# A change to a kernel

A Trainium2 kernel in Tile. Each change is traced through the code before it is run; then its result is given, and at the end why.

## The inputs

From the reference program:

~~~python
D_MODEL = 1024
BATCH = 1
SEQ = 512
DEPTH = 2
HEAD_DIM = 64
EPS = 1e-6
LRU_WIDTH = D_MODEL // 2
LRU_BLOCKS = 8
LRU_BLOCK = LRU_WIDTH // LRU_BLOCKS
LRU_CONV = 4
LRU_C = 8.0
SB_HEADS = 8
SB_WIDTH = SB_HEADS * HEAD_DIM
Q_BLOCK = 128
N_EVEN_SPLITS = 5
SWA_HEADS = D_MODEL // HEAD_DIM
SWA_KV_HEADS = 4
SWA_GROUP = SWA_HEADS // SWA_KV_HEADS
WINDOW = 128
D_FF = 2816
FFN_CONV = 3
N_EVEN = (DEPTH + 1) // 2
N_ODD = DEPTH // 2
N_A_LAYERS = DEPTH // 2
N_B_LAYERS = DEPTH - N_A_LAYERS
DIFF_HEADS = D_MODEL // (2 * HEAD_DIM)
DIL_GROUPS = ((128, 1), (512, 4), (2048, 16))
N_GROUPS = len(DIL_GROUPS)
DIL_HEADS = D_MODEL // HEAD_DIM
D_FF_2 = 4 * D_MODEL
ROPE_THETA = 10000.0
BLOCK = 128
LAM_STD = 0.1
_drawn_inputs = setup_inputs
def setup_inputs(seed=0):
    out = dict(first_inputs(seed))
    for name, value in second_inputs(seed + 1).items():
        if name != "x":
            out[name + "_2"] = value
    return out
def setup_inputs(seed=0):
    import zlib
    import numpy as np
    out = dict(_drawn_inputs(seed))
    spreads = {}
    factors = {'norm_mix_g': 6.274,
     'norm_ffn_g': 5.214,
     'ev_ba': 8.0,
     'ev_bx': 8.0,
     'ev_qn_g': 8.0,
     'ev_kn_g': 8.0,
     'od_qn_g': 8.0,
     'od_kn_g': 8.0,
     'od_sinks': 4.042,
     'ffn_conv_b': 6.882,
     'a_norm_2': 2.862,
     'a_q_gain_2': 5.462,
     'a_k_gain_2': 5.428,
     'a_lam_q1_2': 5.415,
     'a_lam_k1_2': 4.597,
     'a_sub_gain_2': 4.603,
     'kv_norm_2': 8.0,
     'kv_k_gain_2': 8.0,
     'b_norm_2': 8.0,
     'b_q_gain_2': 8.0,
     'm_norm_2': 2.729,
     'a_lam_q2_2': 3.791,
     'a_lam_k2_2': 2.979}
    for name, (base, spread) in spreads.items():
        noise = np.random.default_rng([zlib.crc32(name.encode()), seed]).standard_normal(out[name].shape)
        drawn = base * np.exp(spread * noise) if base else spread * noise
        out[name] = __import__('jax').numpy.asarray(drawn.astype(out[name].dtype))
    for name, factor in factors.items():
        out[name] = (out[name] * factor).astype(out[name].dtype)
    return out
~~~

## The kernel

This version passes the check below. Parts that the changes do not touch are left out, as marked.

~~~python
import heapq
import math
import numpy as np
import concourse.bass as bass
import concourse.tile as tile
from concourse import mybir
from concourse._compat import with_exitstack
F32 = mybir.dt.float32
F32R = mybir.dt.float32r
AF = mybir.ActivationFunctionType
ALU = mybir.AluOpType
AX = mybir.AxisListType
P = 128
S = 512
D = 1024
KC = 8
# ... lines 17 to 181 left out
def body(ctx, tc, I, out, upto=8):
# ... lines 183 to 189 left out
    psp = ctx.enter_context(tc.tile_pool(name="ps", bufs=8, space=bass.MemoryType.PSUM))
# ... lines 191 to 199 left out
    def big(dt=F32, shape=(P, 2, S)):
        return mk("a", shape, dt)
    def tmp(n=S):
# ... lines 203 to 205 left out
    def bank():
        cnt[0] += 1
        return psp.tile([P, S], F32, tag="b", name=f"b{cnt[0]}")
# ... lines 209 to 255 left out
    def mm(cost, *args, lat=0.0):
        def go():
            for o, l, r, st, sp in args:
                T.matmul(o, l, r, start=st, stop=sp)
        return Op("T", cost, go, lat=lat)
# ... lines 261 to 265 left out
    def fr(n):
        return n / 2400 + 0.0133
    fr_ = fr
# ... lines 269 to 272 left out
    xt = const("x", (P, KC, S))
# ... lines 274 to 278 left out
    mcaus = const("mcaus", (P, S))
# ... lines 280 to 320 left out
    class Unit:
        def __init__(s, key, src, shape, gain):
            s.key, s.src, s.shape, s.gain, s.at = key, src, shape, gain, len(plan)
            s.ready, s.left, s.hi, s.lo = ev(), 2, [None, None], [None, None]
        def w(s, k, cols):
            kc, m = s.shape
            h, k = divmod(k, kc // 2)
            o = k * m
            return s.hi[h][:, o + cols.start : o + cols.stop], s.lo[h][:, o + cols.start : o + cols.stop]
# ... lines 330 to 341 left out
    def load(u, h):
        raw, u.hi[h], u.lo[h] = big(shape=(P, 1024)), big(F32R, (P, 1024)), big(F32R, (P, 1024))
        yield dma(raw, u.src[:, h * 1024 : h * 1024 + 1024], 0.5)
        soon = lambda: P_SOON if u.at <= taken[0] + 1 else P_W
        if u.gain is None:
            yield acopy(u.hi[h], raw, prio=soon())
            yield tt(u.lo[h], raw, u.hi[h].bitcast(F32), ALU.subtract, prio=soon())
        else:
            for k in range(4):
                sl, g = slice(k * 256, k * 256 + 256), u.gain[:, 4 * h + k : 4 * h + k + 1]
                yield act(u.hi[h][:, sl], raw[:, sl], AF.Identity, scale=g, prio=soon())
                yield stt(u.lo[h][:, sl], raw[:, sl], g, u.hi[h][:, sl].bitcast(F32), ALU.mult, ALU.subtract, prio=soon())
# ... lines 354 to 364 left out
    class Fm:
        def __init__(s):
            s.n, s.hi, s.lo, s.ready = 0, [], [], []
        def grow(s):
            s.n += 1
            s.hi.append(big(F32R))
            s.lo.append(big(F32R))
            s.ready += [[ev(), ev()] for _ in range(2)]
        def h(s, k):
            return s.hi[k // 2][:, k % 2, :]
        def l(s, k):
            return s.lo[k // 2][:, k % 2, :]
        def free(s):
            put("a", 2 * s.n)
    def fm(n):
        yield ("a", n)
        x = Fm()
        for _ in range(n // 2):
            x.grow()
        return x
    HALF = (slice(0, 256), slice(256, 512))
    def mm3(ps, whi, wlo, hh, hl, first, last):
        n = size(hh)
        return mm(3 * fr(n), (ps, whi, hh, first, False), (ps, whi, hl, False, False), (ps, wlo, hh, False, last))
    kind_of = {}
    ANY = ("pj", "ps", "po")
    def getps(*kinds):
        kinds = kinds or ("pj",)
        kind = next((n for n in kinds if fl.free[n] > 0), kinds[0])
        yield (kind, 1)
        b = bank()
        kind_of[id(b)] = (kind, b)
        return b
    def putps(b):
        put(kind_of.pop(id(b))[0])
    def wt(u, k, j):
        return u.w(k, slice(j * P, (j + 1) * P))
    def proj_fm(u, j, x, ks, k0=0, sl=slice(0, S), kinds=()):
        ps = yield from getps(*kinds)
        for n, k in enumerate(ks):
            for hf in range(2):
                if sl.start < HALF[hf].stop and sl.stop > HALF[hf].start:
                    yield x.ready[k0 + k][hf]
            yield mm3(ps[:, sl], *wt(u, k, j), x.h(k0 + k)[:, sl], x.l(k0 + k)[:, sl], n == 0, n == len(ks) - 1)
        return ps
    def proj_fm_halves(keys, x, then):
        pss, us = [], []
        for hf in range(2):
            sl = HALF[hf]
            for i in range(len(keys)):
                if hf == 0:
                    us.append((yield from take(keys[i])))
                    for j in range(2):
                        pss.append((yield from getps(*ANY)))
                for k in range(8):
                    yield x.ready[k][hf]
                    for j in range(2):
                        yield mm3(pss[2 * i + j][:, sl], *wt(us[i], k, j), x.h(k)[:, sl], x.l(k)[:, sl], k == 0, k == 7)
                if hf == 1:
                    us[i].free()
                    then(i, pss[2 * i : 2 * i + 2])
    def zeros(ps, r):
        return mm(fr(S), (ps, zr, r, True, False))
    def units_k(x, u, release=False):
        yield from u.begin()
        w = yield from take(u.key)
        pss = []
        for tp in range(2):
            pss.append((yield from getps(*ANY)))
        for k in range(8):
            for tp in range(2):
                yield x.ready[k][tp]
                if k == 0:
                    yield zeros(pss[tp], x.h(0))
                for t in range(2):
                    o = pss[tp][:, t * 256 : (t + 1) * 256]
                    tok = slice((2 * tp + t) * P, (2 * tp + t + 1) * P)
                    hh, hl = x.h(k)[:, tok], x.l(k)[:, tok]
                    wh, wl = w.w(k, slice(0, 256))
                    yield mm(3 * fr(256), (o, hh, wh, False, False), (o, hh, wl, False, False), (o, hl, wh, False, k == 7 and t == 1))
            if release and k % 2:
                put("a", 2)
        w.free()
# ... lines 448 to 455 stand in the diff
            for k in range(8):
                yield x.ready[k][tpair]
                hh, hl = x.h(k)[:, tok], x.l(k)[:, tok]
                wh, wl = u.w(k, slice(0, 256))
                yield mm(3 * fr(256), (o, hh, wh, k == 0, False), (o, hh, wl, False, False), (o, hl, wh, False, k == 7))
        return ps
    def rsqrt(y, s, w1, w2, scale=1.0):
        yield [act(w1, s, AF.Ln, bias=eps[:], scale=scale), ts(w2, s, -0.5 * scale, -0.5 * EPS, ALU.mult, ALU.add)]
        yield act(y, w1, AF.Exp, scale=-0.5)
        yield tt(w1, y, w2, ALU.mult)
        yield tt(w1, w1, y, ALU.mult)
        yield stt(y, w1, 1.5, y, ALU.add, ALU.mult)
    def xnorm(hf, xready, r, rdone):
        sl = HALF[hf]
        yield ("t", 2)
        acc, q = tmp(256), tmp(S)
        for k in range(KC):
            yield xready[k][hf]
            if k == 0:
                yield act(acc, xs[k][:, sl], AF.Square)
            else:
                qq = q[:, (k % 2) * 256 : (k % 2) * 256 + 256]
                yield act(qq, xs[k][:, sl], AF.Square)
                yield tt(acc, acc, qq, ALU.add)
        yield ("pt", 1)
        ps = bank()
        yield mm(f4(256), (ps[:, :256], ones, acc, True, True), lat=LAT)
        yield from rsqrt(r[:, sl], ps[:, :256], q[:, :256], q[:, 256:])
        put("pt")
        put("t", 2)
        rdone.set()
    def xnorm_all(xready, rdone):
        yield ("t", 3)
        acc, q = tmp(), [tmp(), tmp()]
        dst = lambda k: q[k % 2] if k else acc
        for k in range(KC):
            yield xready[k][0]
            ops = [act(dst(k), xs[k], AF.Square)]
            if k > 1:
                ops.append(tt(acc, acc, dst(k - 1), ALU.add))
            yield ops
        yield tt(acc, acc, dst(KC - 1), ALU.add)
        yield ("pt", 1)
        ps = bank()
        yield mm(f4(S), (ps, ones, acc, True, True), lat=LAT)
        yield from rsqrt(rstd, ps, q[0], q[1])
        put("pt")
        put("t", 3)
        rdone.set()
    def h_chunk(x, k, hf, r, g, sh=None):
        sl = HALF[hf]
        yield ("t", 1)
        t = tmp(256)
        hi, lo = x.h(k)[:, sl], x.l(k)[:, sl]
        yield stt(t, xs[k][:, sl], g[:, k : k + 1], r[:, sl], ALU.mult, ALU.mult)
        if sh is None:
            yield acopy(hi, t)
            yield tt(lo, t, hi.bitcast(F32), ALU.subtract, prio=P_LO2 if hf else P_LO)
        else:
            yield act(hi, t, AF.Identity, bias=sh[:, k : k + 1])
            yield stt(lo, t, sh[:, k : k + 1], hi.bitcast(F32), ALU.add, ALU.subtract, prio=P_LO2 if hf else P_LO)
        put("t")
        x.ready[k][hf].set()
    rstd = const("rstd", (P, S))
    def norm_h(x, hf, xready, g, sh=None, pre=None):
        done = ev()
        spawn(xnorm(hf, xready, rstd, done), P_SECOND if hf else P_CRIT)
        yield done
        if pre is not None:
            yield pre
        for k in range(KC):
            spawn(h_chunk(x, k, hf, rstd, g, sh), P_SECOND if hf else P_CRIT)
    class Input:
        def __init__(s, g, sh=None, pre=None, special=None):
            s.begun, s.special, s.args = ev(), special, (g, sh, pre)
            after_[0] = s
        def begin(s):
            s.xready = xr_[0]
            spawn(s.go(), P_CRIT)
        def go(s):
# ... lines 536 to 546 left out
    def residual(ps, m, sl, g, done, perm=False):
# ... lines 548 to 556 left out
    def add_proj(u, x, k0, g, j0=0, nj=None, perm=False):
        kc, m = u.shape
        for j in range(m // P):
            ps = yield from proj_fm(u, j, x, range(kc), k0)
            spawn(residual(ps, j0 + j, slice(0, S), g, ev(), perm), P_FIN)
        u.free()
    def add_half(u, hf, x, k0, g, ready=None, j0=0, perm=False, kinds=()):
        kc, m = u.shape
        for j in range(m // P):
            ps = yield from proj_fm(u, j, x, range(kc), k0, HALF[hf], kinds)
            spawn(residual(ps, j0 + j, HALF[hf], g, ev() if ready is None else ready[j0 + j][hf], perm), P_CRIT)
    def add_both(us, hf, g, ready, perm=False):
        sl = slice(0, S) if hf is None else HALF[hf]
        hs = range(2) if hf is None else (hf,)
        for m0 in range(0, KC, 2):
            pss = []
            for i, (u, x, k0) in enumerate(us):
                kc = u.shape[0]
                for j in range(2):
                    if i == 0:
                        last = us[-1][1]
                        pss.append((yield from getps(*(ANY if last.n and all(last.ready[-1][h].done for h in hs) else ()))))
                    for k in range(kc):
                        for h in hs:
                            yield x.ready[k0 + k][h]
                        yield mm3(pss[j][:, sl], *wt(u, k, m0 + j), x.h(k0 + k)[:, sl], x.l(k0 + k)[:, sl],
                                  i == 0 and k == 0, i == len(us) - 1 and k == kc - 1)
# ... lines 584 to 586 left out
    def add_last(us, g):
        r = xr_[0] = new_ready()
        after_[0].begin()
        for hf in range(2):
            yield from add_both(us, hf, g, r)
        for u, _, _ in us:
            u.free()
    def add_last2(wide, pair, g):
        r = xr_[0] = new_ready()
        after_[0].begin()
        for hf in range(2):
            sl = HALF[hf]
            for i, (u, x, k0, j0) in enumerate(pair):
# ... lines 600 to 604 left out
                for ja in range(0, nj, step):
# ... lines 606 to 608 left out
                    for n, (v, k, jj, kk, y) in enumerate(ops):
                        for j in range(step):
                            if n == 0:
                                pss.append((yield from getps(*ANY)))
# ... lines 613 to 658 left out
    def ada_rows(raws, o):
        yield ("pt", 1)
        ps = bank()
        yield mm(2.0, *[(ps[k % 4 * 32 : k % 4 * 32 + 32, :], silu32[:, k, :], raws[k // 2][:, k % 2, :], k < 4, k > 3) for k in range(KC)], lat=LAT)
# ... lines 663 to 665 left out
        yield mm(4 * 0.222, *[(ps[:, i : i + 1], rows[:, i * P : i * P + P], one1, True, True) for i in range(4)], lat=LAT)
# ... lines 667 to 677 left out
    def ada_finish(l, segs):
# ... lines 679 to 689 left out
        ps = bank()
        yield mm(1.0, *[(ps[:, :n], sel4[:, i, :], adap[:, s0 * 32 + i : s0 * 32 + 4 * n : 4], i == 0, i == 3) for i in range(4)], lat=LAT)
# ... lines 692 to 713 left out
    def fin_qk(ps, tp, dst, isq, gain, rope, dup):
# ... lines 715 to 719 left out
        first = [act(sq, ps, AF.Square)]
        if rope is not None:
            C, Sn = rope
            yield first[0]
            ops = []
            for b in range(2):
                o = slice(4 * b, 4 * b + 4)
                ops.append(tt(v3(t)[:, o], v3(ps)[:, o], rep(C[:, 2 * tp + b, :], 4), ALU.mult))
            yield [red(ss, v3(sq))] + ops
            ops = []
            for b in range(2):
                o = slice(4 * b, 4 * b + 4)
                pr = v3(ps)[:, o].rearrange("p h (t d) -> p h t d", t=2)[:, :, ::-1, :]
                ops.append(tt(v3(sq)[:, o].rearrange("p h (t d) -> p h t d", t=2), pr,
                              Sn[:, 2 * tp + b, :].rearrange("p (t d) -> p t d", t=2).unsqueeze(1).to_broadcast([P, 4, 2, 32]), ALU.mult))
            yield ops
            putps(ps)
            yield tt(t, t, sq, ALU.add)
            yield from rsqrt(r, ss, w1, w2, scale=1.0 / 64)
            if not isq:
                yield tt(v3(t), v3(t), bc(r, 64), ALU.mult)
        elif isq:
            yield [first[0], acopy(t, ps)]
            putps(ps)
            yield red(ss, v3(sq))
            yield from rsqrt(r, ss, w1, w2, scale=1.0 / 64)
        else:
            yield [first[0], acopy(t, ps)]
            putps(ps)
            yield red(ss, v3(sq))
            yield from rsqrt(r, ss, w1, w2, scale=1.0 / 64)
            yield tt(v3(t), v3(t), bc(r, 64), ALU.mult)
        if isq:
            yield ts(r, r, SC, None, ALU.mult)
            dst.r[tp] = r
        tk = slice(tp * 256, tp * 256 + 256)
        out = copy if gain is None else (lambda o, a: act(o, a, AF.Identity, scale=gain))
        if not dup:
            yield ("pt", 1)
            pt = bank()
            yield tr([(pt[:, (c * 2 + b) * P : (c * 2 + b + 1) * P], t[:, b * 256 + c * P : b * 256 + (c + 1) * P])
                      for c in range(2) for b in range(2)])
            yield out(dst.t[:, :, tk], pt.rearrange("p (c t) -> p c t", c=2))
            put("pt")
        else:
            yield ("a", 1)
            d = big(shape=(P, 1024))
            d4 = d.rearrange("p (h u d) -> p h u d", u=2, d=64)
            yield [acopy(d4[:, :, 0], v3(t)), vcopy(d4[:, :, 1], v3(t), fast=False)]
            for c2 in range(2):
                yield ("pt", 1)
                pt = bank()
                yield tr([(pt[:, (c * 2 + b) * P : (c * 2 + b + 1) * P], d[:, (b * 4 + c2 * 2 + c) * P : (b * 4 + c2 * 2 + c + 1) * P])
                          for c in range(2) for b in range(2)])
                yield out(dst.t[c2][:, :, tk], pt.rearrange("p (c t) -> p c t", c=2))
                put("pt")
            put("a")
        put("t", 2)
        dst.ready[tp].set()
    def fin_v(ps, tp, dst):
        yield copy(dst.t[:, 2 * tp : 2 * tp + 2, :], ps.rearrange("p (t d) -> p t d", t=2))
        putps(ps)
        dst.ready[tp].set()
    class QK:
        def __init__(s, key, isq=False, gain=None, rope=None, dup=False):
            s.key, s.a = key, (isq, gain, rope, dup)
        def begin(s):
            dup = s.a[3]
            yield ("a", 2 if dup else 1)
            s.dst = Tok([big(), big()] if dup else big())
        def fin(s, ps, tp):
            return fin_qk(ps, tp, s.dst, *s.a)
    class Vu:
        def __init__(s, key):
            s.key = key
        def begin(s):
            yield ("a", 1)
            s.dst = Tok(big(shape=(P, 4, 256)))
        def fin(s, ps, tp):
            return fin_v(ps, tp, s.dst)
    def units(x, *us):
        w = {}
        for tp in range(2):
            for n, u in enumerate(us):
# ... lines 804 to 810 stand in the diff
        return [u.dst for u in us] if len(us) > 1 else us[0].dst
    def singly(x, us):
        dst = []
        for u in us:
            dst.append((yield from units(x, u)))
        return dst
    def qk_unit(key, x, **kw):
        return units(x, QK(key, **kw))
    def v_unit(key, x):
        return units(x, Vu(key))
    def worker(jobs):
        yield ("wk", 1)
        while jobs:
            yield from jobs.pop(0)
        put("wk")
    def start_workers(jobs, n):
        for _ in range(n):
            spawn(worker(jobs), P_ATT)
    def to_fm(ot, blk, y, c0, after=None):
        yield ("pt", 1)
        pt = bank()
        yield tr([(pt[:, (c * 2 + b) * P : (c * 2 + b + 1) * P], ot[:, c, (blk + b) * P : (blk + b + 1) * P])
                  for c in range(2) for b in range(2)])
        sl = slice(blk * P, (blk + 2) * P)
        src = pt.rearrange("p (c t) -> p c t", c=2)
        yield from split(y, c0, sl, src)
        put("pt")
        for c in range(2):
            y.ready[c0 + c][blk // 2].set()
        if after is not None:
            after()
    def split(y, c0, sl, src):
        hi, lo = y.hi[c0 // 2][:, :, sl], y.lo[c0 // 2][:, :, sl]
        yield copy(hi, src)
        yield tt(lo, src, hi.bitcast(F32), ALU.subtract)
    def four_heads(mms, mk_, nk, mx, den, negm, pv, oput, r8=None, norm=None):
        yield ("t", 4)
        yield ("ps", 2)
        pss = [bank(), bank()]
        yield [mm(c, *a, lat=LAT) for c, a in mms(pss)]
        e = [tmp(), tmp()]
        sl = lambda i: slice((i // 2) * 256, (i // 2) * 256 + nk)
        yield [maxmask(e[i % 2][:, sl(i)], pss[i % 2][:, sl(i)], mk_, mx[:, i : i + 1]) for i in (0, 2, 1, 3)]
        put("ps", 2)
        yield from negm()
        yield [act(e[i % 2][:, sl(i)], e[i % 2][:, sl(i)], AF.Exp, bias=mx[:, i : i + 1], scale=SC if r8 is None else r8[:, i : i + 1],
                   accum=den[:, i : i + 1]) for i in range(4)]
        if norm is not None:
            yield from norm()
            yield [either(ts(e[i % 2][:, sl(i)], e[i % 2][:, sl(i)], den[:, i : i + 1], None, ALU.mult),
                          act(e[i % 2][:, sl(i)], e[i % 2][:, sl(i)], AF.Identity, scale=den[:, i : i + 1])) for i in (0, 2, 1, 3)]
        w = [tmp(), tmp()]
        for kb in range(nk // P):
            yield ("pt", 1)
            pt = bank()
            yield tr([(pt[:, n * P : (n + 1) * P], e[i % 2][:, (i // 2) * 256 + kb * P : (i // 2) * 256 + (kb + 1) * P])
                      for n, i in enumerate((0, 2, 1, 3))])
            yield copy(w[kb], pt)
            put("pt")
        yield ("po", 1)
        o = bank()
        nb = nk // P
        same = pv(0, 0) is None
        if same:
            yield mm(f4(256) * nb, *[(o[hp * 64 : hp * 64 + 64, :256], pv(kb, 4), w[kb][:, hp * 256 : hp * 256 + 256], kb == 0, kb == nb - 1)
                                     for kb in range(nb) for hp in range(2)], lat=LAT)
        else:
            yield mm(f4(P) * 2 * nb, *[(o[(i % 2) * 64 : (i % 2) * 64 + 64, (i // 2) * P : (i // 2 + 1) * P], pv(kb, i),
                                        w[kb][:, n * P : (n + 1) * P], kb == 0, kb == nb - 1)
                                       for c in range(2) for kb in range(nb) for n, i in ((c, 2 * c), (2 + c, 2 * c + 1))], lat=LAT)
        put("t", 4)
        yield from oput(o)
        put("po")
    def setup():
        G.memset(ones, 1.0 / D)
        G.memset(eps, EPS)
        G.memset(one1, 1.0)
        G.memset(silu32, 0.0)
        yield Op("D", 0.3, lambda: nc.sync.dma_start(vec, I["vec"]), lat=2.2)
        yield act(silu_c, vv("c"), AF.Silu)
# ... lines 891 to 917 left out
        yield act(e4, la, AF.Exp, scale=-1.0)
# ... lines 919 to 934 left out
    def first_chunk(c, x, ready, nd, loaded):
# ... lines 936 to 940 left out
        ps = bank()
        part = lambda i: ps[i * 32 : i * 32 + 32, :256]
        yield mm(4 * f4(256) / 2 + 0.1, *[(part(k % 4), silu32[:, k, :], raw[k // 4][:, k % 4, :], k < 4, k > 3) for k in range(KC)], lat=LAT)
# ... lines 944 to 947 left out
        yield mm(2 * 0.222, *[(ps[:, 256 + i : 257 + i], rows[:, i * P : i * P + P], one1, True, True) for i in range(2)], lat=LAT)
# ... lines 949 to 960 left out
        yield act(x.h(c), t, AF.Identity, bias=sh)
# ... lines 962 to 972 left out
    def layer0_in():
# ... lines 974 to 977 left out
        ready = spawn(setup(), P_CRIT)
# ... lines 979 to 989 left out
        fw, fr = {}, [ev() for _ in range(KC)]
        loaded = [ev() for _ in range(KC)]
        def chunks():
            prev = []
            for c in range(KC):
# ... lines 995 to 999 left out
                spawn(first_w(c, fw[c], fr[c]), P_CRIT)
# ... lines 1001 to 1010 left out
        for k in range(KC):
            yield fr[k]
            yield x.ready[k][0]
            hi, lo = fw[k]
            if k == 0:
                for ps in pss:
                    yield zeros(ps, hi[:, :S])
            for m in range(3):
                ws = slice(m * 256, m * 256 + 256)
                for b in range(4):
                    tok = slice(b * P, b * P + P)
                    o = pss[2 * m + b // 2][:, (b % 2) * 256 : (b % 2) * 256 + 256]
                    hh, hl = x.h(k)[:, tok], x.l(k)[:, tok]
                    yield mm(3 * fr_(256), (o, hh, hi[:, ws], False, False), (o, hh, lo[:, ws], False, False), (o, hl, hi[:, ws], False, k == KC - 1 and b % 2 == 1))
# ... lines 1025 to 1027 left out
    def layer0(x, pss):
# ... lines 1029 to 1042 left out
        def lru(ps, c):
            yield ("t", 1)
            a = tmp(S + 3)
            G.memset(a[:, 0:3], 0.0)
            yield acopy(a[:, 3 : S + 3], ps)
# ... lines 1048 to 1052 left out
            yield ts(xc, a[:, 3 : S + 3], vec[:, cw + 3 : cw + 4], vv("cb", c), ALU.mult, ALU.add)
            for i in (2, 1, 0):
                yield stt(xc, a[:, i : S + i], vec[:, cw + i : cw + i + 1], xc, ALU.mult, ALU.add)
# ... lines 1056 to 1059 left out
            yield [mm(0.855, (pr, wab[:, 0, c, :], xc, True, True), lat=LAT), mm(0.855, (pi, wab[:, 1, c, :], xc, True, True), lat=LAT)]
# ... lines 1061 to 1089 left out
        def sb_job(q, k, v, y, qb, c, done):
# ... lines 1091 to 1103 left out
            yield [mm(2 * f4h(nk), *[(ps[i][:, :nk], q.t[i * 64 : i * 64 + 64, c, qb * P : nk], k.t[i * 64 : i * 64 + 64, c, :nk], True, True)
# ... lines 1105 to 1122 left out
            yield mm(f4(P) * (qb + 1), *[(o[i * 64 : i * 64 + 64, :P], v.t[:, kb, (2 * c + i) * 64 : (2 * c + i) * 64 + 64],
# ... lines 1124 to 1126 left out
            hi, lo = y.h(c)[:, qb * P : nk], y.l(c)[:, qb * P : nk]
            yield acopy(hi, o[:, :P])
            yield tt(lo, o[:, :P], hi.bitcast(F32), ALU.subtract)
            put("po")
            done[c][qb // 2].hit()
        def heads(hh, q, k, v, y):
# ... lines 1133 to 1149 left out
        for hh in range(2):
            ys.append((yield from fm(2)))
            uk, uq, uv = QK(("evin", 6 + hh), gain=gk0[:]), QK(("evin", 4 + hh), isq=True), Vu(("evin", 8 + hh))
            if hh == 0:
# ... lines 1154 to 1158 left out
                heads(hh, uq.dst, uk.dst, uv.dst, ys[hh])
# ... lines 1160 to 1162 left out
            else:
# ... lines 1164 to 1166 left out
                heads(hh, q, k, v, ys[hh])
# ... lines 1168 to 1173 left out
    def out_quarters(key, ys, made=None, g=None, pre=None, perm=False, order=(0, 1, 2, 3)):
# ... lines 1175 to 1177 left out
        for n in (0, 2):
            us = []
            for i in order[n : n + 2]:
# ... lines 1181 to 1183 left out
                us.append((u, ys[i], 0))
            if n == 0:
                yield from add_both(us, None, g, None, perm)
                for u, _, _ in us:
                    u.free()
            else:
                yield from add_last(us, g)
# ... lines 1191 to 1193 left out
    def ffn(l, x, g, gdone):
        mids = {}
        def fin(pg, pu, c, mid):
            yield ("t", 2)
            a, y = tmp(S + 2), tmp()
            k = c % 8
            G.memset(a[:, 0:2], 0.0)
            yield acopy(a[:, 2 : S + 2], pg)
            putps(pg)
            cw = VEC[f"fcw{l}"][0] + c * 3
            yield ts(y, a[:, 2 : S + 2], vec[:, cw + 2 : cw + 3], vv(f"fcb{l}", c), ALU.mult, ALU.add)
            yield stt(y, a[:, 1 : S + 1], vec[:, cw + 1 : cw + 2], y, ALU.mult, ALU.add)
            yield stt(y, a[:, 0:S], vec[:, cw : cw + 1], y, ALU.mult, ALU.add)
# ... lines 1207 to 1307 left out
    def layer1(x):
        kd, vd = yield from units(x, QK(("odin", 4), gain=gk1[:], dup=True), Vu(("odin", 5)))
        jobs = []
        def job(g, n, q, y, done):
# ... lines 1312 to 1335 left out
            def oput(o):
                yield from split(y, 0, slice(n * P, (n + 1) * P), o[:, :256].rearrange("p (c t) -> p c t", c=2))
# ... lines 1338 to 1361 left out
    def rope_tab(o, gq, dst):
# ... lines 1363 to 1371 left out
        for hh in range(2):
            a, b = slice(hh * 32, hh * 32 + 32), slice(32 - hh * 32, 64 - hh * 32)
# ... lines 1374 to 1376 left out
    def layer2(x, tabs):
        jobs = []
        def job(q, k, v, qb, hd, ss, done):
# ... lines 1380 to 1390 left out
            yield [mm(f4h(nk), (pss[c][:, :nk], q.t[c * 64 : c * 64 + 64, hd, qb * P : nk], k.t[c * 64 : c * 64 + 64, hd, :nk], True, True), lat=LAT)
                   for c in range(2)]
            yield [maxmask(e[c][:, :nk], pss[c][:, :nk], mcaus[:, S - nk :], mx[:, c : c + 1]) for c in range(2)]
# ... lines 1394 to 1409 left out
            yield mm(f4(128) * (qb + 1), *[(o[:, :P], w[:, kb * P : (kb + 1) * P], v.t[:, kb, hd * P : (hd + 1) * P],
# ... lines 1411 to 1455 left out
    def h_perm(x, k, order, ready, h0=0, h1=2):
# ... lines 1457 to 1459 left out
        sl = slice(256 * h0, 256 * h1)
# ... lines 1461 to 1463 left out
        yield tts(t.rearrange(order, r=4, j=32), v(xs[k]), v(rstd), ALU.mult)
# ... lines 1465 to 1477 left out
    def layer3(x, tabs):
# ... lines 1479 to 1504 left out
        def group12(t1, t2, o1, m1, d1, fin):
            done = Latch(4, lambda: (put("a", 3), fin.set()))
            for n in range(4):
                def mms(pss, n=n):
                    sl = slice(n * P, (n + 1) * P)
# ... lines 1510 to 1752 left out
def prep(i):
    f = {k: np.asarray(v) for k, v in i.items()}
    a = {}
    a["x"] = np.ascontiguousarray(f["x"][0].T.reshape(KC, P, S).transpose(1, 0, 2))
# ... lines 1757 to 1782 left out
    q4 = np.zeros((P, 4, P), np.float32)
# ... lines 1784 to 1792 left out
    lw = np.zeros((2, 4, P, P), np.float32)
# ... lines 1794 to 1818 left out
    a["mcaus"] = np.concatenate([np.zeros((P, 384), np.float32), np.where(q <= p, z, neg).astype(np.float32)], 1)
# ... lines 1820 to 1825 left out
    ang = np.arange(S, dtype=np.float32)[:, None] * inv[None, :]
# ... lines 1827 to 1829 left out
    nat_ = np.arange(S)
# ... lines 1831 to 1834 left out
def kernel(**inputs):
# ... lines 1836 to 1843 left out
    out = nc.dram_tensor("out_0_dram", (P, KC, S), F32, kind="ExternalOutput").ap()
# ... lines 1845 to 1848 left out
    return np.ascontiguousarray(got.transpose(1, 0, 2).reshape(D, S).T)[None]
~~~

## The check

Each version is built for the chip and then run in the instruction-level simulator with its race detector on. The run must end, and the outputs must be finite and agree with the reference within bounds. A version can fail by a data race, a semaphore race, a deadlock, NaN or inf, wrong values, a read of memory that it has not written, or a refusal by the build. The simulator fills memory that was never written with NaN and refuses most reads of bytes that still belong to an earlier tile. Tile gives a tile its slot at its first write; tiles of one tag take their slots in the order in which the code first writes them, while other ready work may be reordered; a deadlock over slots is found when the kernel is built.

## Change 1, to the kernel above

~~~diff
--- before.py
+++ after.py
@@ -448,8 +448,19 @@
         for tp in range(2):
             spawn(u.fin(pss[tp], tp), P_FIN)
         return u.dst
-    def proj_tm(u, x, tpair, kinds=()):
+    def proj_tm(u, x, tpair, kinds=(), first=False):
         ps = yield from getps(*kinds)
+        if first:
+            for k in range(8):
+                yield x.ready[k][tpair]
+                if k == 0:
+                    yield zeros(ps, x.h(0))
+                for t in range(2):
+                    tok = slice((2 * tpair + t) * P, (2 * tpair + t + 1) * P)
+                    o, hh, hl = ps[:, t * 256 : (t + 1) * 256], x.h(k)[:, tok], x.l(k)[:, tok]
+                    wh, wl = u.w(k, slice(0, 256))
+                    yield mm(3 * fr(256), (o, hh, wh, False, False), (o, hh, wl, False, False), (o, hl, wh, False, k == 7 and t == 1))
+            return ps
         for t in range(2):
             o = ps[:, t * 256 : (t + 1) * 256]
             tok = slice((2 * tpair + t) * P, (2 * tpair + t + 1) * P)
@@ -804,7 +815,7 @@
                 if tp == 0:
                     yield from u.begin()
                     w[n] = yield from take(u.key)
-                ps = yield from proj_tm(w[n], x, tp, ANY if len(us) > 1 else ())
+                ps = yield from proj_tm(w[n], x, tp, ANY if len(us) > 1 else (), len(us) > 1 and n == tp == 0)
                 spawn(u.fin(ps, tp), P_FIN)
                 if tp == 1:
                     w[n].free()
~~~

### Trace

1. The diff, hunk by hunk.
 - Hunk 1, signature: `proj_tm` gains `first=False`.
 - Hunk 1, body: with `first` set, one PSUM bank `ps` (tag "b", P x 512 fp32) is opened by `zeros(ps, x.h(0))`. It is then filled k-outer, with t=0 and t=1 in columns 0..255 and 256..511. No matmul after `zeros` has start set. The events used are `x.ready[k][tpair]`. The SBUF operands are `x.h(k)`, `x.l(k)` and `u.w(k, ...)`.
 - Hunk 2: `units` passes `len(us) > 1 and n == tp == 0`, so only the first unit of a multi-unit call, on its first token pair, takes the new path.

2. Condition. `n == tp == 0` is the chain `n == tp and tp == 0`. With two units, as in `units(x, QK(("odin", 4), gain=gk1[:], dup=True), Vu(("odin", 5)))` in `layer1`, the trips (tp, n) are (0,0), (0,1), (1,0), (1,1). Only (0,0) gives True. `singly` and `qk_unit` pass one unit, so they keep the old path. `layer1` is a printed caller that certainly reaches the new one, with tpair = 0.

3. Is the accumulation right when two column groups are open together in one bank? `zeros` is `mm(fr(S), (ps, zr, r, True, False))`, a 512-column matmul with start set, covering all 2 KiB of the bank. The Trainium skill's PSUM page says a `first_mm` matmul clears the bits over the bank and quadrants and sets them for what it writes. A later matmul without it then adds.
 - k=0, t=0 adds three products to columns 0..255; t=1 adds three to 256..511.
 - k=4 does the same.
 - k=7, t=1 carries the only stop.

 No second start comes between, so no partial sum is lost. The added term must be 0, which holds only if `r` is finite. That operand is taken up in step 6.

4. Indices and operand shapes. With tpair 0, `tok` is 0..127 for t=0 and 128..255 for t=1. Stationary `hh` is 128 x 128, moving `wh` is 128 x 256, and output `o` is 128 x 256 fp32, half a bank. The three products hi·hi, hi·lo and lo·hi match the left-over old path, `(o, hh, wh, ...), (o, hh, wl, ...), (o, hl, wh, ...)`. Row t lands in column half t, as `fin_qk` reads it. `u.w(k, slice(0, 256))` uses the same method and slice as the old path. No new name lacks a definition.

5. Are the token reads of the new k loop covered? Each k yields `x.ready[k][0]` before reading `x.h(k)[:, tok]` with tok inside 0..255. `h_chunk` for hf=0 writes `x.h(k)[:, sl]` and `x.l(k)[:, sl]` with `sl = HALF[0]` = 0..255, and ends with `x.ready[k][hf].set()`. So the real products at k=0, k=4 and k=7 read written bytes.

6. Which columns does `zeros` read, and who has written them? The call is `zeros(ps, x.h(0))`, and `h` returns `s.hi[k // 2][:, k % 2, :]`, all 512 columns. The only event yielded before it is `x.ready[0][0]`, since tpair is 0 and k is 0. For columns 256..511 the printed half-wise writer is `h_chunk(x, 0, 1, ...)`, which sets `x.ready[0][1]`. Nothing in the new branch yields that event. So the moving operand covers 256 columns that the wait does not cover.

7. Could another printed wait order half 1 before this call? In `units`, the steps before `proj_tm` at (0,0) are `u.begin()`, which takes two "a" slots, and `take(u.key)`, which takes weights. `getps(*ANY)` takes a bank. None of these waits on x. The old path waited for `x.ready[k][0]` and read only `tok` inside that half, so it did not need half 1 at (0,0).

8. When is half 1 of the layer's input made? `add_last` calls `after_[0].begin()` and then runs `for hf in range(2)`, half 0 of the residual before half 1. `norm_h` spawns `xnorm` for a half, waits for `done`, then spawns its eight `h_chunk`s, half 1 at `P_SECOND` and half 0 at `P_CRIT`. Before chunk 0 of half 1 can be written, `xnorm` for half 1 must see `xready[k][1]` for all eight k. The ones matmul, `rsqrt` and the `stt` must then run. After the last half-1 projection matmul is issued, that chain still lies ahead, while chunk 0 of half 0 depends only on half-0 work. The body of `Input.go` and the priority queue are left out, so the exact order is not printed. Nevertheless, the half-wise events exist to let tp=0 start first.

9. Does Tile repair this? Tile orders a read after the writes already traced. A read traced before the half-1 write gains no wait on it; the later write only waits for the read. So the matmul reads columns 256..511 of a tile whose first write covered only columns 0..255. The tile comes from `big(F32R)`, tag "a", which is recycled through earlier layers; by `layer1` those bytes most likely still belong to an earlier tile, and the simulator refuses that read. Were the slot fresh, the bytes would be NaN.

10. Is `units_k` a counterexample? It has the same `zeros(pss[tp], x.h(0))` after `x.ready[0][0]`, but its callers are not in the printed lines. `h_perm` defaults to `h0=0, h1=2`, hence 0..511 in one write, and `first_chunk` writes `x.h(c)` whole. With an x written whole, the read is safe. `layer0_in` feeds `hi[:, :S]` of a weight instead. None of these closes the half-wise case.

11. Remaining places. The bank is returned by `fin_qk` through `putps(ps)` as before, with one bank per call, so no extra slot is held. The matmul order on TensorE puts `zeros` first, and the PSUM page says matmuls start and complete in program order. The consumer reads after the last matmul through Tile's dependency. No deadlock is visible.

12. Weighing. Arithmetic, flags, indices and bank counts hold. The fault is `zeros(ps, x.h(0))` reading columns 256..511 under an event for columns 0..255. It depends on half 1 being emitted later, which the printed half-by-half structure strongly suggests for `layer1`. The forecast is a refused read of another tile's bytes, ranked above NaN from unwritten memory. A pass remains possible only if left-out lines make x whole before the call.

Verdict before the run: it reads memory that it has not written, or goes out of bounds (chance of passing: 22 in 100).

### Result

The version read memory that it had not written, or went out of bounds.

~~~text
RuntimeError: Attempt to read data for sbuf tensor a936_5588 (id: 746) accessed memory that's potentially conflicting with
  - a497_2650 (line 199, id: 388)
~~~

## Trying a fix

Steps 6 and 9 found it: a936_5588, the tile read, is most likely `x.h(0)`, and a497_2650 the earlier tile under its unwritten half. `zeros` needs 512 finite columns already written; the taken weights supply them, as in `layer0_in`. `units_k` passed unchanged and stays.

~~~diff
--- before.py
+++ after.py
@@ -455,5 +455,5 @@
                 yield x.ready[k][tpair]
                 if k == 0:
-                    yield zeros(ps, x.h(0))
+                    yield zeros(ps, u.hi[0][:, :S])
                 for t in range(2):
                     tok = slice((2 * tpair + t) * P, (2 * tpair + t + 1) * P)
~~~

`u.hi[0]` is a 1024-column F32R tile, so `[:, :S]` fits the bank, and the following products read the same weights. Half 1 of `x` is no longer read at (0,0). The start flag and its full-bank reach stay. The residual risks are that the left-out `take` returns something without `hi`, or that the altered issue order exposes a second fault; both look small, since the old path already used these weights at once. Chance of passing: 88 in 100.

The patched version passed the check.

The run confirms that taking the 512 columns from the weights removes the refused read and shows no second fault; it was not run on a chip. The patch cures the fault, adds no wait on the second half of `x`, and keeps the k-outer order. That `take` returns a unit with `hi` already written rests on left-out lines. `units_k` has the same `zeros` line; it passed and is untested in the patched form.

## Why change 1 failed

The check refuses most reads of bytes that still belong to an earlier tile, this matmul's among them, and multiplying them by zero in the matmul does not exempt the read. Before the change, `proj_tm` had no dummy operand: each product at (0,0) read `tok`, inside the half whose event it had awaited.

On a chip (not run) the stale values would meet `zr`, named as zeros though its fill is left out, so finite bytes add 0; only NaN or inf bits would harm the bank.

The trace in hindsight. The forecast was right. Step 6 decided it, setting the 512 columns of `x.h(0)` against an event for 256 of them; step 9 added that Tile gives an early read no wait on a write traced later. Both hold. Step 10 says that `h_perm` makes 0..511 "in one write", but the lines in which it writes x are left out. The result settles the doubt in step 9 between an earlier tile's bytes and NaN from a fresh slot: an earlier tile is named. The passing run of the patched version, which changed only this operand, bears out that the operand was the fault, so x was not whole before the call that failed, the doubt left in step 12. Step 8 rested on the unseen body of `Input.go` and the unseen priority queue. The message does not say that the failing call is the one in `layer1`.

To carry over. When a change adds a read, such as the moving operand of a matmul used only to open a PSUM bank, compare the full extent of that read with the columns already written, even if the operand is multiplied by zeros. A read that spans two halves written separately must come after both writes; otherwise narrow the read or take another operand whose read columns are already written.
